# Two-branch attention layer with top-k selection, gating, projection and layer norm

A Trainium2 kernel in raw Bass, and a series of changes to it. Each change is traced through the code, then its result is given.

`schedule()` builds one list, `ORDER`, and the loops on `pe`, `act`, `dve` and `pool` walk it, each taking the stages that concern it. Weight blocks arrive by DMA in three `raw` slots; `act` writes a high part, and `pool` or `dve` subtracts it to get a low part, into four ring slots or two extra ones. Projection jobs on `pe` accumulate three matmul passes in the two banks of `ps_j`, which `act` and `dve` empty, counted by `job_mm`, `job_act` and `job_dve`. Sixteen attention groups, eight for each branch, then go through the stages `S`, `X`, `R`, `TP` and `PV`: scores in `ps_s`, exponentials in `pr`, transposes through `ps_t` into `pt`, and value products in `ps_o`. Counting semaphores order the engines, and the waits are mostly computed from job, group and block numbers.

## The inputs

The reference program's inputs, by name, type and shape:

~~~text
x: float32 [1, 512, 1024]
meta_tokens: float32 [16, 1024]
ln_emb_g: float32 [1024]
ln_emb_b: float32 [1024]
w_in: float32 [1, 1024, 3560]
w_uq: float32 [1, 256, 768]
q_norm_g: float32 [1, 256]
w_ukv: float32 [1, 128, 1024]
kv_norm_g: float32 [1, 128]
rel_bias: float32 [32, 8]
w_out: float32 [1, 1024, 1024]
ln_post_g: float32 [1, 1024]
ln_post_b: float32 [1, 1024]
~~~

## The kernel

This version passes the check below. Parts that the changes do not touch are left out, as marked.

~~~python
import math
from contextlib import ExitStack
import concourse.bass as bass
import concourse.mybir as mybir
import numpy as np
F32 = mybir.dt.float32
F32R = mybir.dt.float32r
BF16 = mybir.dt.bfloat16
ALU = mybir.AluOpType
ACT = mybir.ActivationFunctionType
AX_X = mybir.AxisListType.X
P = 128
D = 1024
DC = D // P
META = 16
NQ = 512
T = META + NQ
QT = NQ // P
TILES = [(4, META), (0, P), (1, P), (2, P), (3, P)]
CUT = (512, 512, 512, 320)
HIGH_BY_DVE = (2, 4, 6)
HEADS = 8
HD = 64
PAIRS = HEADS // 2
ROPE = 32
QL = 256
KVL = 128
TOPK = 128
PICKED = TOPK - META
ROUNDS = PICKED // 8
BUCKETS = 32
ALPHA = 2.0 ** 0.25
LN_EPS = 1e-5
RMS_EPS = 1e-6
SCALE_A = HD ** -0.5
SCALE_B = (HD + ROPE) ** -0.5
SCALE_W = HEADS ** -0.5
MASKED = -float(2.0 ** 100)
FUTURE = -1e38
TAKEN = -3.4e38
QA, KA, VA, GA, QI, KI, WI, CQ, CKV, KPE, GB = 0, 512, 1024, 1536, 2048, 2560, 2624, 2632, 2888, 3016, 3048
CHUNKS = [(128 * j, min(128, T - 128 * j)) for j in range(5)]
NK = [META + 128 * (i + 1) for i in range(QT)]
POFF = [0, 144, 416, 816]
PW = 1344
SOFF = [800, 0, 1024, 272]
UNITS = [[3, 1, 0], [2]]
CO = [0, 512, 912, 1184, 1328]
IOFF = [896, 1024, 512, 0]
IW = 1280
VECW = 656
RING = 4
RAW = 3
BLOCKS = ([("cq", 0), ("cq", 1), ("ckv", 0), ("kpe", 0), ("ki", 0)] + [("qi", p) for p in range(PAIRS)]
          + [("gate", c) for c in range(DC)] + [("uqpe", 0), ("uv", 0), ("uqk", 1)])
BLOCKS += [("va", 0), ("va", 1), ("va", 2), ("va", 3), ("uqk", 3)]
for _p in range(PAIRS):
    BLOCKS += [("qa", _p), ("ka", _p)]
BLOCKS += [("out", g) for g in range(8)]
WIDE = {("cq", 0), ("ckv", 0), ("va", 0), ("va", 2)}
EXTRA = [("out", 4), ("out", 5)]
NB = {b: n for n, b in enumerate(BLOCKS)}
UP = [(("uv", 0), 4), (("uqk", 1), 0), (("uqk", 1), 3), (("uqk", 3), 0)]
SLOT, PREV = [], []
_pos, _owner = 0, {}
for _b in BLOCKS:
    if _b in WIDE and _pos % 2:
        _pos += 1
    if _b in EXTRA:
        SLOT.append(RING + EXTRA.index(_b))
        PREV.append(None)
        continue
    SLOT.append(_pos % RING)
    PREV.append(_owner.get(_pos % RING))
    _owner[_pos % RING] = len(SLOT) - 1
    _pos += 1
LOW_BY_DVE = [b in (("out", 0), ("out", 2), ("out", 4)) for b in BLOCKS]
def last_reader(b):
    kind, n = BLOCKS[b]
    return {"cq": ("cq", 0, 4), "ckv": ("ckv", 0, 4), "kpe": ("ckv", 0, 4), "ki": ("ki", 0, 1),
            "uqpe": ("qpe", 1, 1), "uv": ("kn", 0, 1), "uqk": ("kn", 2 if n == 1 else 3, 1), "va": ("va", n // 2, 4),
            "ka": ("ka", n, 1), "out": ("out", n, 3)}.get(kind, (kind, n, 0))
def schedule():
    order, loaded = [], [0]
    def need(block, extra=0):
        while loaded[0] < len(BLOCKS) and (loaded[0] <= NB[block] or extra):
            prev = PREV[loaded[0]]
            if (prev is not None and ("J",) + last_reader(prev) not in order
                    or BLOCKS[loaded[0]] in EXTRA and ("S", 2 * HEADS - 1) not in order):
                assert loaded[0] > NB[block], (block, BLOCKS[prev])
                break
            extra -= loaded[0] > NB[block]
            order.append(("W", loaded[0]))
            loaded[0] += 1
    def job(kind, n=0, m=0, extra=1):
        block = {"cq": ("cq", 1), "ckv": ("kpe", 0), "ki": ("ki", 0), "qpe": ("uqpe", 0), "uv": ("uv", 0),
                 "qn": UP[n % PAIRS][0], "kn": UP[n % PAIRS][0], "va": ("va", 2 * n + 1)}.get(kind, (kind, n))
        need(block)
        order.append(("J", kind, n, m))
        need(block, extra)
    for t in range(5):
        job("cq", 0, t)
    for t in range(5):
        job("ckv", 0, t)
    order.append(("RMS",))
    job("ki", 0, 0)
    job("ki", 0, 1)
    job("qi", 0)
    job("qi", 1)
    order.append(("LOW", 0))
    job("gate", 0)
    order.append(("LOW", 1))
    rounds = list(range(ROUNDS))
    for h in range(HEADS):
        order.append(("I", h))
        if h in (2, 4):
            job("gate", h // 2)
        if h in (1, 3):
            job("qi", h // 2 + 2)
        if h % 2:
            order.append(("RES", h // 2))
    for c in range(3, DC):
        job("gate", c)
        order.append(("TOPK", rounds.pop(0)))
        if c % 2:
            order.append(("TOPK", rounds.pop(0)))
    for g in range(2):
        job("qpe", g, 0)
        job("qpe", g, 1)
    order.append(("TOPK", rounds.pop(0)))
    for t in range(5):
        job("uv", 0, t)
    order.append(("ZERO",))
    job("qn", 0)
    job("kn", 0, 0)
    job("kn", 0, 1)
    va = [(g, t) for g in range(2) for t in range(5)]
    outs = [(g, t) for g in range(4) for t in range(QT)]
    for g in range(2 * HEADS):
        p = (g % HEADS) // 2
        more = p + 1 < PAIRS
        if g < HEADS:
            jobs = [("va", *va.pop(0)) for _ in range((2, 1, 1, 1, 2, 1, 2, 0)[g])]
            if g % 2 and more:
                jobs = [("qn", p + 1)] + jobs + [("kn", p + 1, 0), ("kn", p + 1, 1)]
            if g == HEADS - 1:
                jobs = [("qa", 0), ("ka", 0, 0), ("ka", 0, 1)]
        elif more:
            jobs = [("ka", p + 1, 0), ("ka", p + 1, 1)] if g % 2 else [("qa", p + 1)]
        else:
            jobs = [("out", *outs.pop(0)) for _ in range(6)]
        order += [("S", g), ("X", g)]
        values = [("PV", g - 2)] if g >= 2 else []
        if g < HEADS - 1:
            order += [("R", g)]
            if g == 0:
                order.append(("TOPK", rounds.pop(0)))
            if jobs[0][0] == "qn":
                job(*jobs.pop(0), extra=0)
            order += values
        elif not more:
            order += values
            job(*jobs.pop(0), extra=0)
            order += [("R", g)]
        else:
            order += [("R", g)]
        if g == HEADS - 1:
            order.append(("BIAS",))
        for j in jobs:
            job(*j, extra=int(j[0] == "out"))
        if HEADS - 1 <= g and more:
            order += values
        if g:
            order.append(("TP", g - 1))
        need(BLOCKS[0], 2)
        if g < HEADS and rounds:
            order.append(("TOPK", rounds.pop(0)))
        if g == HEADS - 3:
            assert not rounds
            order.append(("MASK",))
        if g == 2 * HEADS - 3:
            order += [("MIX", c) for c in (4, 5, 6, 7)]
        if g == 2 * HEADS - 2:
            order += [("MIX", 0), ("MIX", 1)]
    order += [("PV", 2 * HEADS - 2), ("TP", 2 * HEADS - 1), ("MIX", 2)]
    while outs:
        job("out", *outs.pop(0))
    order.append(("PV", 2 * HEADS - 1))
    need(("out", 5))
    order += [("EARLY", 0), ("EARLY", 1), ("MIX", 3)]
    for t in range(QT):
        job("out", 4, t)
        job("out", 5, t)
        order.append(("LNA", t))
        if t:
            order.append(("LNC", t - 1))
        job("out", 6, t)
        job("out", 7, t)
        order.append(("LNB", t))
    order.append(("LNC", QT - 1))
    return order
ORDER = schedule()
JOBS = [s[1:] for s in ORDER if s[0] == "J"]
NJ = {j: n for n, j in enumerate(JOBS)}
EMPTY = {"cq": (1, 0), "ckv": (1, 0), "ki": (2, 2), "qi": (2, 2), "gate": (1, 0), "qpe": (0, 1), "uv": (1, 0),
         "qn": (1, 1), "kn": (1, 1), "va": (1, 0), "qa": (2, 2), "ka": (4, 4), "out": (0, 1)}
BY_ACT, BY_DVE = [0], [0]
for _j in JOBS:
    BY_ACT.append(BY_ACT[-1] + EMPTY[_j[0]][0])
    BY_DVE.append(BY_DVE[-1] + EMPTY[_j[0]][1])
BLOCK_OF = {"cq": lambda n, m: [("cq", 0), ("cq", 1)], "ckv": lambda n, m: [("ckv", 0), ("kpe", 0)],
            "ki": lambda n, m: [("ki", 0)], "qpe": lambda n, m: [("uqpe", 0)], "uv": lambda n, m: [("uv", 0)],
            "qn": lambda n, m: [UP[n][0]], "kn": lambda n, m: [UP[n][0]],
            "va": lambda n, m: [("va", 2 * n), ("va", 2 * n + 1)]}
MIXED = [s[1] for s in ORDER if s[0] == "MIX"]
LAST_JOB = [NJ[last_reader(_b)] for _b in range(len(BLOCKS))]
LAST_IN_JOB = max(n for n, j in enumerate(JOBS) if j[0] != "out")
TOPK_OPS = 2 * QT
def build(nc, x, meta, ln_emb_g, ln_emb_b, rel_bias, ln_post_g, ln_post_b, weights, gains, onehot, cos_t,
          sin_t, out):
    bias_dram = nc.dram_tensor("bias_by_distance", (HEADS, P, VECW), F32, kind="Internal").ap()
    ctx = ExitStack()
    with ctx:
        def sb(name, shape, dt=F32, into=None):
            return (into or ctx).enter_context(nc.sbuf_tensor(name, shape, dt))
        def sem(name):
            return ctx.enter_context(nc.semaphore(name))
# ... lines 228 to 290 left out
        ps_s = ctx.enter_context(nc.psum_tensor("ps_s", [P, 1536], F32))
        ps_t = ctx.enter_context(nc.psum_tensor("ps_t", [P, 1024], F32))
        ps_o = ctx.enter_context(nc.psum_tensor("ps_o", [P, 512], F32))
        ps_j = ctx.enter_context(nc.psum_tensor("ps_j", [P, 2, 512], F32))
# ... lines 295 to 358 left out
        def hbank(c):
            return (ps_s[:, 512:1024], ps_o[:, :], ps_t[:, 512:1024], ps_j[:, 1, :])[c % 4]
        def lbank(k):
            return (ps_s if k % 2 == 0 else ps_t)[:, 0:T]
        def cells(buf, b):
            kind = BLOCKS[b][0]
            rows = {"uv": 7, "uqk": 6 if BLOCKS[b][1] == 1 else 3}.get(kind, DC)
            cols = {"kpe": 72, "ki": HD}.get(kind, P)
            return buf[:, 0:rows, 0:cols]
        def raw_of(b):
            return cells(raw[:, b % RAW, :, :], b)
        def ring_of(high, b):
            buf, slot = (wh if high else wl), SLOT[b]
            if slot >= RING:
                buf, slot = (wxh if high else wxl), slot - RING
            return cells(buf[:, :, slot * P:slot * P + P], b)
        def low_made(eng, b):
            eng.wait_ge(w_low, LOW_BY_DVE[:b + 1].count(False))
            if any(LOW_BY_DVE[:b + 1]):
                eng.wait_ge(w_low_dve, LOW_BY_DVE[:b + 1].count(True))
        def slot_free(eng, b):
            if PREV[b] is not None:
                eng.wait_ge(job_mm, LAST_JOB[PREV[b]] + 1)
            if SLOT[b] >= RING:
                eng.wait_ge(s_neg, 4 * HEADS)
        def low_part(eng, b, done):
            eng.wait_ge(w_high, b + 1)
            slot_free(eng, b)
            eng.tensor_tensor(ring_of(False, b), raw_of(b), ring_of(True, b).bitcast(F32),
                              ALU.subtract).then_inc(done, 1)
        def high_part(act, b):
            act.wait_ge(raw_in[b % RAW], 16 * (b // RAW + 1))
            slot_free(act, b)
            act.activation(ring_of(True, b), raw_of(b), ACT.Copy).then_inc(w_high, 1)
        def q_free(act, kind, n):
            if kind == "qi" and n >= 2:
                act.wait_ge(i_mm, 3 * (2 * n - 2))
            if kind == "qa":
                act.wait_ge(i_mm, 3 * HEADS)
                if n >= 2:
                    act.wait_ge(s_mm, 2 * (HEADS + 2 * n - 2))
        def k_free(act, n):
            if n:
                act.wait_ge(s_mm, 2 * (HEADS + 2 * n))
            else:
                act.wait_ge(s_mm, 2 * HEADS)
                act.wait_ge(job_mm, NJ["kn", PAIRS - 1, 1] + 1)
                act.wait_ge(rope_t, 2)
                act.wait_ge(low_dve, 5)
                act.wait_ge(qpe_in, 32 * PAIRS)
        block = ctx.enter_context(nc.Block())
        @block.sync
        def _(sp):
# ... lines 412 to 415 left out
            sp.dma_start(rb[:, :], rel_bias).then_inc(par_in, 16)
            sp.dma_start(oh_sb, onehot).then_inc(oh_in, 16)
            for b in range(len(BLOCKS)):
                if b >= RAW:
                    low_made(sp, b - RAW)
                sp.dma_start(raw_of(b), cells(weights[b], b)).then_inc(raw_in[b % RAW], 16)
                if b == 3:
                    sp.dma_start(cos_sb[:, :], cos_t).then_inc(tab_in, 16)
                    sp.dma_start(sin_sb[:, :], sin_t).then_inc(tab_in, 16)
                if b == 5:
                    sp.wait_ge(vec_cp, 2)
                    sp.dma_start(bias_dram, vec_sb.unsqueeze(1).broadcast_to((HEADS, P, VECW))).then_inc(vec_out, 16)
                if b == 6:
                    sp.wait_ge(x_t, DC + 1)
                    sp.dma_start(emb_g, ln_emb_g.partition_broadcast(P)).then_inc(emb_in, 16)
                    sp.dma_start(emb_b, ln_emb_b.partition_broadcast(P)).then_inc(emb_in, 16)
            sp.wait_ge(t_mm, 6 * HEADS)
            sp.dma_start(post_g, ln_post_g[0].partition_broadcast(P)).then_inc(post_in, 16)
            sp.dma_start(post_b, ln_post_b[0].partition_broadcast(P)).then_inc(post_in, 16)
            for t in range(QT):
                for s, done in ((slice(CUT[t], D), y_done), (slice(0, CUT[t]), y_pool)):
                    sp.wait_ge(done, t + 1)
                    sp.dma_start(out[0, t * P:(t + 1) * P, s], res[:, t, s]).then_inc(y_out, 16)
            sp.wait_ge(y_out, 2 * 16 * QT)
        @block.gpsimd
        def _(pool):
# ... lines 442 to 455 left out
            for stage, *arg in ORDER:
                if stage == "W":
                    if not LOW_BY_DVE[arg[0]]:
                        low_part(pool, arg[0], w_low)
                elif stage == "RES":
# ... lines 461 to 487 left out
        def _(act):
            def spread_bias(h):
                src = bass.AP(bias_dram.tensor, h * P * VECW, [[VECW - 1, P], [1, T]])
                act.dma_start(bias[:, h, :], src).then_inc(bias_in[h], 16)
            for n in range(6):
                if n < 5:
# ... lines 494 to 520 left out
            for stage, *arg in ORDER:
# ... lines 522 to 524 left out
                elif stage == "J":
# ... lines 526 to 530 left out
                    if kind == "cq":
                        r = CHUNKS[m][1]
                        act.activation(low[0:r, m, 0:QL], bank[0:r, 0:QL], ACT.Copy).then_inc(job_act, 1)
                    elif kind == "ckv":
                        r = CHUNKS[m][1]
                        act.activation(low[0:r, m, QL:QL + 200], bank[0:r, 0:200], ACT.Copy).then_inc(job_act, 1)
                    elif kind == "ki":
                        for v in range(2):
                            act.activation(ki[HD * v:HD * v + HD, v, 264 * m:264 * m + 264], bank[0:HD, 0:264],
                                           ACT.Copy).then_inc(job_act, 1)
                    elif kind in ("qi", "qa"):
                        q_free(act, kind, n)
                        for e in range(2):
                            act.activation(qs[0:HD, n % 2, e, :], bank[HD * e:HD * e + HD, :], ACT.Copy,
                                           scale=SCALE_A).then_inc(job_act, 1)
                    elif kind == "gate":
                        if n == 0:
                            act.wait_ge(vec_out, 16)
                        act.activation(mix[:, n, :], bank, ACT.Silu).then_inc(job_act, 1)
                    elif kind == "uv":
                        r = CHUNKS[m][1]
                        act.activation(v_b[0:r, m, :], bank[0:r, :], ACT.Copy).then_inc(job_act, 1)
                    elif kind == "qn":
                        act.wait_ge(rope_t, n // 2 + 1)
                        if n:
                            act.wait_ge(s_mm, 4 * n)
                        for e in range(2):
                            r = 32 * ((2 * n + e) % 4)
                            act.dma_start(q_b[HD:HD + 32, e, :], qpe[r:r + 32, n // 2, :]).then_inc(qpe_in, 16)
                        act.activation(q_b[0:HD, 0, :], bank[0:HD, :], ACT.Copy).then_inc(job_act, 1)
                    elif kind == "kn":
                        if n:
                            act.wait_ge(s_mm, 4 * n)
                        act.activation(k_b[0:HD, 0, 264 * m:264 * m + 264], bank[0:HD, 0:264],
                                       ACT.Copy).then_inc(job_act, 1)
                    elif kind == "va":
                        r = CHUNKS[m][1]
# ... lines 568 to 570 left out
                        act.activation(v_a[0:r, m, 256 * n:256 * n + 256], bank[0:r, 0:256],
                                       ACT.Copy).then_inc(job_act, 1)
                    elif kind == "ka":
                        k_free(act, n)
                        for e in range(2):
                            for v in range(2):
                                act.activation(ks[HD * v:HD * v + HD, e, v, 264 * m:264 * m + 264],
                                               bank[HD * e:HD * e + HD, 0:264], ACT.Copy).then_inc(job_act, 1)
                elif stage == "BIAS":
                    act.wait_ge(vec_out, 16)
                    act.wait_ge(s_mm, 2 * HEADS)
                    act.wait_ge(job_mm, NJ["kn", PAIRS - 1, 1] + 1)
                    act.wait_ge(rope_t, 2)
                    act.wait_ge(low_dve, 5)
# ... lines 585 to 605 left out
                elif stage == "I":
                    h = arg[0]
                    for u in range(3):
                        act.wait_ge(i_mm, 3 * h + u + 1)
                        if h >= 2:
                            act.wait_ge(i_add, 4 * (h - 1))
                        elif h == 0 and u == 0:
                            act.wait_ge(low_t, 4)
                        w = (512, 512, 256)[u]
                        act.activation(pr[:, h % 2, 512 * u:512 * u + w], ps_s[:, 512 * u:512 * u + w],
                                       ACT.Relu).then_inc(i_relu, 1)
                elif stage == "X":
                    g = arg[0]
                    k = g % 2
                    if HEADS <= g < 2 * HEADS - 1:
                        spread_bias(g - HEADS + 1)
                    for n, i in enumerate(UNITS[0] + UNITS[1]):
                        act.wait_ge(s_neg, 2 * g + (1 if n < 3 else 2))
                        if n == 0 and 2 <= g <= HEADS:
                            act.wait_ge(t_mm, 3 * (g - 1))
                        if n == 0 and g >= 2:
                            act.wait_ge(r_done, 2 * (g - 1))
                        if n == 0 and g < 2:
                            act.wait_ge(i_add, 4 * HEADS)
                        dst = pr[:, k, POFF[i]:POFF[i] + NK[i]]
                        src = ps_s[:, SOFF[i]:SOFF[i] + NK[i]] if g < HEADS else dst
                        act.activation(dst, src, ACT.Exp, bias=nm[:, k, n:n + 1],
                                       scale=SCALE_B if g < HEADS else 1.0,
                                       accum_out=den[:, k, n:n + 1]).then_inc(e_done, 1)
                elif stage == "TP":
                    g = arg[0]
                    k = g % 2
                    act.wait_ge(t_mm, 3 * g + 1)
                    if g >= 2:
                        act.wait_ge(o_mm, g - 1)
                    act.activation(pt[:, k, 0:512], ps_t[:, 0:512], ACT.Copy).then_inc(t_act, 1)
                    act.wait_ge(t_mm, 3 * g + 3)
                    act.activation(pt[:, k, CO[2] + META:CO[2] + META + 256], ps_t[:, 0:256], ACT.Copy)
                    act.activation(pt[:, k, CO[3] + META:CO[3] + META + P], ps_t[:, 256:384],
                                   ACT.Copy).then_inc(t_act, 1)
                elif stage == "MIX":
                    c = arg[0]
                    act.wait_ge(o_mix, PAIRS + 1 + c if c < 4 else c - 3)
                    act.wait_ge(job_mm, LAST_IN_JOB + 1)
                    act.activation(hh[:, c, 0:NQ], mix[:, c, :], ACT.Copy).then_inc(mix_h, 1)
                elif stage == "LNB":
                    t = arg[0]
                    act.wait_ge(stats, 5 + t + 1)
                    act.activation(rstd[:, t:t + 1], mv[:, t, 1:2], ACT.Sqrt, bias=eps_ln[:, 0:1]).then_inc(root, 1)
# ... lines 655 to 660 left out
        def _(dve):
# ... lines 662 to 664 left out
            for n in range(6):
                if n < 5:
                    t, r = TILES[n]
                    src = x_meta if t == 4 else res[:, t, :]
                    dve.wait_ge(x_in[t], 16)
                    dve.bn_stats(st[0:r, t, 0, :], src[0:r, 0:512]).then_inc(bn_s, 1)
                    dve.bn_stats(st[0:r, t, 1, :], src[0:r, 512:1024]).then_inc(bn_s, 1)
                if n:
                    u, q = TILES[n - 1]
# ... lines 674 to 702 left out
            for stage, *arg in ORDER:
                if stage == "W":
                    if LOW_BY_DVE[arg[0]]:
                        low_part(dve, arg[0], w_low_dve)
                elif stage == "J":
# ... lines 708 to 711 left out
                        dve.wait_ge(job_mm, j + 1)
                    if kind in ("cq", "ckv"):
                        r, k, w = CHUNKS[m][1], int(kind == "ckv"), (KVL if kind == "ckv" else QL)
                        a = low[0:r, m, QL * k:QL * k + w]
                        dve.wait_ge(job_act, BY_ACT[j + 1])
                        if kind == "cq" and m == 0:
                            dve.wait_ge(made, 6)
                        if k or m:
                            dve.wait_ge(ssq, 5 * k + m)
                        dve.tensor_tensor_reduce(tmp[0:r, 1, 0:w], a, a, 1.0, 0.0, ALU.mult, ALU.add,
                                                 sq[0:r, k, m:m + 1]).then_inc(ssq, 1)
                    elif kind == "ki":
                        dve.wait_ge(job_act, BY_ACT[j + 1])
                        s = slice(264 * m, 264 * m + 264)
                        for v in range(2):
                            dve.tensor_tensor(ki[HD - HD * v:P - HD * v, v, s], bank[0:HD, 0:264],
                                              ki[HD * v:HD * v + HD, v, s].bitcast(F32),
                                              ALU.subtract).then_inc(job_dve, 1)
                    elif kind in ("qi", "qa"):
                        for e in range(2):
                            dve.wait_ge(job_act, BY_ACT[j] + e + 1)
                            dve.scalar_tensor_tensor(out=qs[HD:P, n % 2, e, :], in0=bank[HD * e:HD * e + HD, :],
                                                     scalar=SCALE_A, in1=qs[0:HD, n % 2, e, :].bitcast(F32),
                                                     op0=ALU.mult, op1=ALU.subtract).then_inc(job_dve, 1)
                    elif kind == "qpe":
                        tab = sin_sb if m else cos_sb
                        dve.wait_ge(tab_in, 32)
                        if n and not m:
                            dve.wait_ge(rope_t, n)
                        dve.tensor_tensor(tmp[:, m, :], bank, tab[:, META:T], ALU.mult).then_inc(job_dve, 1)
                        if m:
                            dve.wait_ge(job_dve, BY_DVE[j + 1])
                            dve.tensor_tensor(qpe[:, n, :], tmp[:, 0, :], tmp[:, 1, :], ALU.add).then_inc(rope_t, 1)
                    elif kind == "qn":
                        if n:
                            dve.wait_ge(s_mm, 4 * n)
                        dve.tensor_copy(q_b[0:HD, 1, :], bank[HD:P, :]).then_inc(job_dve, 1)
                    elif kind == "kn":
                        if n:
                            dve.wait_ge(s_mm, 4 * n)
                        dve.tensor_copy(k_b[0:HD, 1, 264 * m:264 * m + 264], bank[HD:P, 0:264]).then_inc(job_dve, 1)
                    elif kind == "ka":
                        s = slice(264 * m, 264 * m + 264)
                        for e in range(2):
                            dve.wait_ge(job_act, BY_ACT[j] + 2 * e + 2)
                            for v in range(2):
                                dve.tensor_tensor(ks[HD - HD * v:P - HD * v, e, v, s],
                                                  bank[HD * e:HD * e + HD, 0:264],
                                                  ks[HD * v:HD * v + HD, e, v, s].bitcast(F32),
                                                  ALU.subtract).then_inc(job_dve, 1)
                    elif kind == "out":
                        y = res[:, m, 256 * (n % 4):256 * (n % 4) + 256]
                        if n == 0:
                            dve.wait_ge(res_done, 2 * m + 2)
                        if n < 4:
                            dve.scalar_tensor_tensor(out=y, in0=y, scalar=ALPHA, in1=bank[:, 0:256], op0=ALU.mult,
                                                     op1=ALU.add).then_inc(job_dve, 1)
                        else:
                            dve.wait_ge(job_dve, BY_DVE[NJ["out", n - 4, m] + 1])
                            dve.tensor_tensor(y, y, bank[:, 0:256], ALU.add).then_inc(job_dve, 1)
                elif stage == "RMS":
                    dve.wait_ge(root, 7)
                    dve.reciprocal(rq[:, :, :], rq[:, :, :]).then_inc(ssq, 1)
                    dve.wait_ge(ssq, 11)
                    for t, (_, r) in enumerate(CHUNKS):
                        for k, (a, b) in enumerate([(0, QL), (QL, QL + KVL)]):
                            dve.tensor_scalar(low[0:r, t, a:b], low[0:r, t, a:b], rq[0:r, k, t:t + 1], None,
                                              ALU.mult).then_inc(ssq, 1)
# ... lines 780 to 883 left out
                elif stage == "PV" and arg[0] % 2:
                    g = arg[0]
                    c = (g // 2 + 4) % 8
                    dve.wait_ge(o_mm, g + 1)
                    dve.wait_ge(job_act, BY_ACT[NJ["gate", c, 0] + 1])
                    dve.tensor_tensor(mix[:, c, :], ps_o[:, :], mix[:, c, :], ALU.mult).then_inc(o_mix, 1)
                elif stage == "MIX":
# ... lines 891 to 918 left out
        def _(pe):
# ... lines 920 to 939 left out
            def passes(dst, weights, states, rows, flip=False, ready=None, part=(True, True)):
                (wa, wb), (ha, hb) = weights, states
                n, count = 0, 3 * len(rows)
                for r in rows:
                    if ready:
                        ready(r)
                    for w, h in ((wa, ha), (wa, hb), (wb, ha)):
                        a, b = (h(r), w(r)) if flip else (w(r), h(r))
                        last = pe.matmul(dst, a, b, start=n == 0 and part[0], stop=n == count - 1 and part[1])
                        n += 1
                return last
            def both(high, low_, f):
                return (lambda r: f(high, r)), (lambda r: f(low_, r))
            def output_part(n, m, start, end):
                high, low_, s = wh, wl, SLOT[NB["out", n]] * P
                if s >= RING * P:
                    high, low_, s = wxh, wxl, s - RING * P
                base = 4 if n < 4 else 0
                def ready(i):
                    pe.wait_ge(mix_h, MIXED.index(base + i) + 1)
                    pe.wait_ge(mix_l, MIXED.index(base + i) + 1)
                dst = ps_j[:, NJ["out", n, m] % 2, 0:256].rearrange("p (a n) -> p a n", a=2)
                return passes(dst, both(high, low_, lambda x, i: x[:, 2 * i:2 * i + 2, s:s + P]),
                              both(hh, hl, lambda x, i: x[:, base + i, m * P:m * P + P]), range(start, end),
                              flip=True, ready=ready if n in (0, 4, 5) and m == 0 else None, part=(start == 0, end == 4))
            for stage, *arg in ORDER:
                if stage == "EARLY":
                    n = 4 + arg[0]
                    j = NJ["out", n, 0]
                    pe.wait_ge(w_high, NB["out", n] + 1)
                    low_made(pe, NB["out", n])
                    pe.wait_ge(job_act, BY_ACT[j - 1])
                    pe.wait_ge(job_dve, BY_DVE[j - 1])
                    output_part(n, 0, 0, 3)
                elif stage == "J":
# ... lines 975 to 981 left out
                    if j >= 2:
                        pe.wait_ge(job_act, BY_ACT[j - 1])
                        if BY_DVE[j - 1]:
                            pe.wait_ge(job_dve, BY_DVE[j - 1])
# ... lines 986 to 1040 left out
                elif stage == "I":
                    h = arg[0]
                    if h == 0:
                        n = NJ["ki", 0, 1] + 1
                        pe.wait_ge(job_act, BY_ACT[n])
                        pe.wait_ge(job_dve, BY_DVE[n])
                        pe.wait_ge(low_act, 3)
                        pe.wait_ge(low_dve, 3)
                    if h % 2 == 0:
                        n = NJ["qi", h // 2, 0] + 1
                        pe.wait_ge(job_act, BY_ACT[n])
                        pe.wait_ge(job_dve, BY_DVE[n])
                    for u, tiles in enumerate([[3], [2, 0], [1]]):
# ... lines 1054 to 1062 left out
                elif stage == "S":
# ... lines 1064 to 1066 left out
                    if g < HEADS and e == 0:
                        n = NJ["kn", p, 1] + 1
                        pe.wait_ge(job_act, BY_ACT[n])
                        pe.wait_ge(job_dve, BY_DVE[n])
                        pe.wait_ge(qpe_in, 32 * (p + 1))
                        if p == 0:
                            pe.wait_ge(low_dve, 5)
                    if g >= HEADS and e == 0:
                        n = max(NJ["ka", p, 1], NJ["qa", p, 0]) + 1
                        pe.wait_ge(job_act, BY_ACT[n])
                        pe.wait_ge(job_dve, BY_DVE[n])
                        if p == 0:
# ... lines 1079 to 1104 left out
                elif stage == "TP":
                    g = arg[0]
                    src = pr[:, g % 2, :]
                    pe.wait_ge(scaled, 4 * g + 4)
                    if g == 0:
# ... lines 1110 to 1113 left out
                    for i in range(QT):
                        last = pe.transpose(ps_t[:, i * P:(i + 1) * P], src[:, POFF[i]:POFF[i] + P], ident[:, :])
                    last.then_inc(t_mm, 1)
                    if g:
                        pe.wait_ge(t_dve, g)
                    for i in range(1, QT):
                        pe.transpose(ps_t[:, 512 + (i - 1) * P:512 + i * P], src[:, POFF[i] + P:POFF[i] + 2 * P],
                                     ident[:, :])
                    for i in range(QT):
                        a = POFF[i] + P * (i + 1)
                        last = pe.transpose(ps_t[0:META, 896 + 32 * i:928 + 32 * i], src[96:P, a:a + META],
                                            ident[96:P, 96:P])
                    last.then_inc(t_mm, 1)
                    pe.wait_ge(t_act, 2 * g + 1)
                    for n, (i, j) in enumerate([(2, 2), (3, 2), (3, 3)]):
                        a = POFF[i] + P * j
                        last = pe.transpose(ps_t[:, n * P:(n + 1) * P], src[:, a:a + P], ident[:, :])
                    last.then_inc(t_mm, 1)
                elif stage == "PV":
                    g = arg[0]
                    h, e, k = g % HEADS, g % 2, g % 2
                    v = v_b if g < HEADS else v_a
                    if g == 0:
                        pe.wait_ge(wi_cp, 1)
                        pe.wait_ge(job_act, BY_ACT[NJ["uv", 0, 4] + 1])
                    if g == HEADS:
                        pe.wait_ge(job_act, BY_ACT[NJ["va", 1, 4] + 1])
                    if e == 0 and g:
                        pe.wait_ge(o_mix, g // 2)
                    pe.wait_ge(t_act, 2 * g + 2)
                    pe.wait_ge(t_dve, g + 1)
                    for j, (t0, r) in enumerate(CHUNKS):
                        q0 = max(0, P * j - META)
                        last = pe.matmul(ps_o[HD * e:HD * e + HD, q0:NQ], v[0:r, j, HD * h:HD * h + HD],
                                         pt[0:r, k, CO[j]:CO[j] + NQ - q0], start=j == 0, stop=j == 4)
                    last.then_inc(o_mm, 1)
def weight_blocks(w_in, w_uq, w_ukv, w_out):
    got = np.zeros((len(BLOCKS), P, DC, P), np.float32)
    win = w_in[0].reshape(DC, P, -1).transpose(1, 0, 2)
    wout = w_out[0].reshape(DC, P, -1).transpose(1, 0, 2)
    wuq = w_uq[0].reshape(2, P, HEADS, HD + ROPE).transpose(1, 0, 2, 3)
    wukv = w_ukv[0].reshape(P, HEADS, 2 * HD)
    swap = [*range(ROPE // 2, ROPE), *range(ROPE // 2)]
    for b, (kind, n) in enumerate(BLOCKS):
        if kind == "kpe":
            got[b, :, :, 0:32] = win[:, :, KPE:KPE + 32]
# ... lines 1160 to 1183 left out
def tables():
    half = BUCKETS // 2
    k = np.arange(VECW)
    dist = np.maximum(np.where(k <= T, NK[-1] - P - k, NK[-1] - P + VECW - k), 0)
    far = half + (np.log(np.maximum(dist, 1).astype(np.float32) / np.float32(half))
                  / np.float32(math.log(128 / half)) * np.float32(BUCKETS - half)).astype(np.int32)
    bucket = np.where(dist < half, dist, np.minimum(far, BUCKETS - 1))
    onehot = (np.arange(BUCKETS)[:, None] == bucket[None, :]).astype(np.float32)
    freq = np.float32(10000.0) ** (-np.arange(0, ROPE, 2, dtype=np.float32) / np.float32(ROPE))
    ang = np.arange(T, dtype=np.float32)[None, :] * freq.astype(np.float32)[:, None]
    cos, sin = np.cos(ang), np.sin(ang)
    return onehot, np.tile(np.concatenate([cos, cos]), (4, 1)), np.tile(np.concatenate([-sin, sin]), (4, 1))
NAMES = ["x", "meta_tokens", "ln_emb_g", "ln_emb_b", "rel_bias", "ln_post_g", "ln_post_b"]
def kernel(**inputs):
# ... lines 1198 to 1207 left out
    args = [nc.dram_tensor(n, a.shape, mybir.dt.from_np(a.dtype), kind="ExternalInput").ap()
            for n, a in arrays.items()]
    out = nc.dram_tensor("out", (1, NQ, D), F32, kind="ExternalOutput").ap()
# ... lines 1211 to 1214 left out
~~~

## The check

Each version is built for the chip and then run in the instruction-level simulator with its race detector on. The run must end, and the outputs must be finite and agree with the reference within bounds. A version can fail by a data race (a PSUM bank conflict among them), a semaphore race, a deadlock, NaN or inf, wrong values, a read of memory that it has not written, or a refusal by the build. The simulator fills memory that was never written with NaN and refuses most reads of bytes that still belong to an earlier tile.

## Change 1, to the kernel above

~~~diff
--- before.py
+++ after.py
@@ -102,11 +102,15 @@
         job("cq", 0, t)
     for t in range(5):
         job("ckv", 0, t)
+        if t in (1, 4):
+            order.append(("RES", t // 4))
     order.append(("RMS",))
     job("ki", 0, 0)
     job("ki", 0, 1)
     job("qi", 0)
+    order.append(("RES", 2))
     job("qi", 1)
+    order.append(("RES", 3))
     order.append(("LOW", 0))
     job("gate", 0)
     order.append(("LOW", 1))
@@ -117,12 +121,10 @@
             job("gate", h // 2)
         if h in (1, 3):
             job("qi", h // 2 + 2)
-        if h % 2:
-            order.append(("RES", h // 2))
     for c in range(3, DC):
         job("gate", c)
         order.append(("TOPK", rounds.pop(0)))
-        if c % 2:
+        if c == 5:
             order.append(("TOPK", rounds.pop(0)))
     for g in range(2):
         job("qpe", g, 0)
@@ -142,7 +144,7 @@
         if g < HEADS:
             jobs = [("va", *va.pop(0)) for _ in range((2, 1, 1, 1, 2, 1, 2, 0)[g])]
             if g % 2 and more:
-                jobs = [("qn", p + 1)] + jobs + [("kn", p + 1, 0), ("kn", p + 1, 1)]
+                jobs = [("qn", p + 1), ("kn", p + 1, 0), ("kn", p + 1, 1)] + jobs
             if g == HEADS - 1:
                 jobs = [("qa", 0), ("ka", 0, 0), ("ka", 0, 1)]
         elif more:
@@ -166,23 +168,28 @@
             order += [("R", g)]
         if g == HEADS - 1:
             order.append(("BIAS",))
+        between = [] if HEADS <= g and more and g % 2 == 0 else [jobs.pop()]
         for j in jobs:
             job(*j, extra=int(j[0] == "out"))
-        if HEADS - 1 <= g and more:
+        if g:
+            order.append(("TP", g - 1))
+        for j in between:
+            job(*j, extra=int(j[0] == "out"))
+        if HEADS - 1 <= g and (more or g == HEADS - 1):
             order += values
         if g:
-            order.append(("TP", g - 1))
+            order.append(("TQ", g - 1))
         need(BLOCKS[0], 2)
         if g < HEADS and rounds:
             order.append(("TOPK", rounds.pop(0)))
-        if g == HEADS - 3:
+        if g == HEADS - 2:
             assert not rounds
             order.append(("MASK",))
         if g == 2 * HEADS - 3:
             order += [("MIX", c) for c in (4, 5, 6, 7)]
         if g == 2 * HEADS - 2:
             order += [("MIX", 0), ("MIX", 1)]
-    order += [("PV", 2 * HEADS - 2), ("TP", 2 * HEADS - 1), ("MIX", 2)]
+    order += [("TP", 2 * HEADS - 1), ("PV", 2 * HEADS - 2), ("TQ", 2 * HEADS - 1), ("MIX", 2)]
     while outs:
         job("out", *outs.pop(0))
     order.append(("PV", 2 * HEADS - 1))
@@ -425,7 +432,7 @@
                 if b == 5:
                     sp.wait_ge(vec_cp, 2)
                     sp.dma_start(bias_dram, vec_sb.unsqueeze(1).broadcast_to((HEADS, P, VECW))).then_inc(vec_out, 16)
-                if b == 6:
+                if b == 4:
                     sp.wait_ge(x_t, DC + 1)
                     sp.dma_start(emb_g, ln_emb_g.partition_broadcast(P)).then_inc(emb_in, 16)
                     sp.dma_start(emb_b, ln_emb_b.partition_broadcast(P)).then_inc(emb_in, 16)
@@ -639,6 +646,9 @@
                     if g >= 2:
                         act.wait_ge(o_mm, g - 1)
                     act.activation(pt[:, k, 0:512], ps_t[:, 0:512], ACT.Copy).then_inc(t_act, 1)
+                elif stage == "TQ":
+                    g = arg[0]
+                    k = g % 2
                     act.wait_ge(t_mm, 3 * g + 3)
                     act.activation(pt[:, k, CO[2] + META:CO[2] + META + 256], ps_t[:, 0:256], ACT.Copy)
                     act.activation(pt[:, k, CO[3] + META:CO[3] + META + P], ps_t[:, 256:384],
@@ -1124,6 +1134,9 @@
                         last = pe.transpose(ps_t[0:META, 896 + 32 * i:928 + 32 * i], src[96:P, a:a + META],
                                             ident[96:P, 96:P])
                     last.then_inc(t_mm, 1)
+                elif stage == "TQ":
+                    g = arg[0]
+                    src = pr[:, g % 2, :]
                     pe.wait_ge(t_act, 2 * g + 1)
                     for n, (i, j) in enumerate([(2, 2), (3, 2), (3, 3)]):
                         a = POFF[i] + P * j
~~~

The change rewrites parts of `schedule()`, moving `RES`, `TOPK`, `MASK` and several jobs, loads `emb_g` and `emb_b` earlier, and splits a `TQ` stage off `TP`. Two things are to be checked: whether `ORDER` holds each `PV` entry exactly once, the one emitted around `g == HEADS - 1` included, and whether every wait on `t_mm`, `t_act` and `o_mm` is met with `PV` between `TP` and `TQ`.

For `g` equal to 7, `p` is 3 and `more` is False, so `elif not more:` runs `order += values` with `values` equal to `[("PV", 5)]`. Further down, `if HEADS - 1 <= g and (more or g == HEADS - 1):` is true for the same 7 and appends `values` again. `ORDER` therefore holds `("PV", 5)` twice, the second time behind the job `("ka", 0, 1)`. No other group passes both of these lines.

The waits around the second entry are met, but too early. On `pe`, `t_act` of 12 and `t_dve` of 6 were reached for the first entry, and `e` of 1 skips the wait on `o_mix`, so five matmuls write partitions 64 to 127 of `ps_o` again. On `dve`, `dve.wait_ge(o_mm, g + 1)` asks for 6, which the first entry already posted. `dve` reads all 128 partitions of `ps_o` while `pe` writes that bank, and nothing orders the two.

A further fault is that `mix[:, 6, :]` is multiplied twice; the unordered read comes first, since it feeds that second product.

Verdict: it fails with a data race.

Result: the version failed with a data race.

~~~text
PsumBankConflict: PSUM bank conflict (core 0): DVE READ(ps_o) and the earlier PE WRITE(ps_o) both use PSUM bank 5, partitions 64-95, and nothing orders them: the earlier instruction is PE instruction #1306 and engine DVE is only synchronized with PE instructions through #1302. Two engines may not access one 2048-byte PSUM bank within the same 32-partition quadrant at the same time, reads included and whether or not their bytes overlap (here partitions 64-127 on PE and 0-127 on DVE): the bank is one single-ported RAM per partition and the hardware does not arbitrate. On trn2 the NEFF runs to completion and NRT reports TRAINIUM_NC_ERROR_TYPE_PSUM_COLLISION (NRT_EXEC_COMPLETED_WITH_ERR, code 1004), a colliding read can return corrupted data and a colliding Activation or DVE write is mostly dropped; measured for every pairing of a PE write, an Activation read or write and a DVE read or write in one block, clean across quadrants and across banks. Order the two with a semaphore wait, or put them on different banks. (neuron-cc's scheduler fences such pairs, in a pass concourse does not run; Tile serializes the accesses to each PSUM bank.)
[cut]
~~~

## Change 2, to the kernel above

~~~diff
--- before.py
+++ after.py
@@ -74,7 +74,7 @@
     PREV.append(_owner.get(_pos % RING))
     _owner[_pos % RING] = len(SLOT) - 1
     _pos += 1
-LOW_BY_DVE = [b in (("out", 0), ("out", 2), ("out", 4)) for b in BLOCKS]
+LOW_BY_DVE = [n >= NB["qa", 1] and b not in (("out", 1), ("out", 3)) for n, b in enumerate(BLOCKS)]
 def last_reader(b):
     kind, n = BLOCKS[b]
     return {"cq": ("cq", 0, 4), "ckv": ("ckv", 0, 4), "kpe": ("ckv", 0, 4), "ki": ("ki", 0, 1),
@@ -728,8 +728,8 @@
                                               ki[HD * v:HD * v + HD, v, s].bitcast(F32),
                                               ALU.subtract).then_inc(job_dve, 1)
                     elif kind in ("qi", "qa"):
+                        dve.wait_ge(job_act, BY_ACT[j + 1])
                         for e in range(2):
-                            dve.wait_ge(job_act, BY_ACT[j] + e + 1)
                             dve.scalar_tensor_tensor(out=qs[HD:P, n % 2, e, :], in0=bank[HD * e:HD * e + HD, :],
                                                      scalar=SCALE_A, in1=qs[0:HD, n % 2, e, :].bitcast(F32),
                                                      op0=ALU.mult, op1=ALU.subtract).then_inc(job_dve, 1)
@@ -751,9 +751,9 @@
                             dve.wait_ge(s_mm, 4 * n)
                         dve.tensor_copy(k_b[0:HD, 1, 264 * m:264 * m + 264], bank[HD:P, 0:264]).then_inc(job_dve, 1)
                     elif kind == "ka":
+                        dve.wait_ge(job_act, BY_ACT[j + 1])
                         s = slice(264 * m, 264 * m + 264)
                         for e in range(2):
-                            dve.wait_ge(job_act, BY_ACT[j] + 2 * e + 2)
                             for v in range(2):
                                 dve.tensor_tensor(ks[HD - HD * v:P - HD * v, e, v, s],
                                                   bank[HD * e:HD * e + HD, 0:264],
~~~

The change gives `dve` the low parts of all blocks from `("qa", 1)` on except `("out", 1)` and `("out", 3)`, and makes its `qi`, `qa` and `ka` jobs wait once for all copies. Two things are to be checked: whether `low_made` counts `w_low` and `w_low_dve` correctly for every block, and whether each wait `dve` makes in `low_part` is met by steps earlier in `ORDER`.

`BLOCKS` has 41 entries, and `NB["qa", 1]` is 27. The new list is True for 27 to 33, 35 and 37 to 40, twelve blocks, and False for 29. `pool` takes the False blocks and `dve` the True ones at their `W` entries, in rising order. For `("out", 0)`, number 33, `low_made` asks for `w_low` of 27 and `w_low_dve` of 7, which are all parts of blocks 0 to 33. Every prefix adds up, since `LOW_BY_DVE[:b + 1]` is the list that assigned the work.

In `low_part`, `dve` waits for `w_high`. `act` posts it in `high_part` from a `raw` slot that `sp` refills after `low_made` of block `b - RAW`, an earlier `W`. `slot_free` asks for the last job of the former owner, and `need` appends a `W` only once that job is in `order`: block 27 follows `("va", 1, 4)`. Blocks 37 and 38 stand behind `("S", 15)`, and `dve` already makes the `s_neg` wait for 37.

The `qi`, `qa` and `ka` jobs now wait for 2, 2 and 4 copies. `q_free` and `k_free` ask for no `job_dve`, so the copies of a job do not wait there for its own subtractions.

Verdict: it passes the check.

Result: the version passed the check.

## Change 3, to the kernel above

~~~diff
--- before.py
+++ after.py
@@ -166,13 +166,16 @@
             order += [("R", g)]
         if g == HEADS - 1:
             order.append(("BIAS",))
+        if g >= HEADS - 1:
+            need(BLOCKS[0], 2)
         for j in jobs:
             job(*j, extra=int(j[0] == "out"))
         if HEADS - 1 <= g and more:
             order += values
         if g:
             order.append(("TP", g - 1))
-        need(BLOCKS[0], 2)
+        if g < HEADS - 1:
+            need(BLOCKS[0], 2)
         if g < HEADS and rounds:
             order.append(("TOPK", rounds.pop(0)))
         if g == HEADS - 3:
~~~

The change places the call `need(BLOCKS[0], 2)` ahead of the loop over the remaining jobs in groups from `HEADS - 1` on and leaves it after `TP` in earlier groups. Two things are to be checked: whether the `job_mm` and `s_neg` counts that `slot_free` awaits come from steps ahead of each moved `W`, and whether every later `need` finds its block loaded or loadable without tripping its assertion.

Wherever it is called, `need` appends a `W` over a former owner only when `("J",) + last_reader(prev)` is in `order`. In group 7 the moved call follows the job `("qa", 0)`. Block 28 takes the slot of `("uqk", 3)`, last read by `("kn", 3, 1)` in group 5, and block 29 that of `("qa", 0)`, so both `job_mm` counts come from jobs ahead. Blocks 37 and 38 have no owner and need `s_neg` of 32. They are held until `("S", 15)` is in `order`, and the call in group 15 puts them behind `S`, `X` and `R` of that group; `("X", 15)` itself awaits 32.

In the moved call the assertion compares with `NB[BLOCKS[0]]`, which is 0, and cannot trip. Group 6 ends with 28 blocks loaded, and the calls in groups 7 to 14 bring this to 30, 31, 32, 33, 34, 35, 36 and 37. Block 27 is needed in group 8, 28 in 9, 29 in 10, 30 in 11, 31 in 12, 32 in 13, 33 and 34 in 14, 35 in 15, and 36 to 40 after the loop. Each was appended in an earlier group, so every later `need` finds its block.

Verdict: it passes the check.

Result: the version passed the check.

## Change 4, to the kernel above

~~~diff
--- before.py
+++ after.py
@@ -182,7 +182,7 @@
             order += [("MIX", c) for c in (4, 5, 6, 7)]
         if g == 2 * HEADS - 2:
             order += [("MIX", 0), ("MIX", 1)]
-    order += [("PV", 2 * HEADS - 2), ("TP", 2 * HEADS - 1), ("MIX", 2)]
+    order += [("TP", 2 * HEADS - 1), ("PV", 2 * HEADS - 2), ("TQ", 2 * HEADS - 1), ("MIX", 2)]
     while outs:
         job("out", *outs.pop(0))
     order.append(("PV", 2 * HEADS - 1))
~~~

The change puts the last `TP` ahead of `("PV", 2 * HEADS - 2)` in `schedule()` and adds a `TQ` entry after that `PV`. Two things are to be checked: whether the last `TP` can finish on every engine with only the `o_mm`, `t_act` and `t_dve` counts produced before it, and whether the engine loops do all required transposes and copies given how they treat `TQ`.

`("PV", 13)` is appended in group 15, ahead of these entries, so `o_mm` reaches 14 before the last `TP`. On `act`, `("TP", 15)` waits for `o_mm` of `g - 1`, which is 14; the count guards `pt[:, 1, :]`, which `PV` 13 read. On `pe` it waits for `t_dve` of 15, one for each of `TP` 0 to 14, and for `t_act` of 31. Those fifteen stages give 30, and the first copy of `("TP", 15)`, made after `t_mm` of 46, gives the next. `("PV", 14)` contributes to none of these counts.

`("PV", 14)` then needs `o_mix` of 7, from the odd `PV` 1 to 13, and `t_act` of 30 and `t_dve` of 15. It reads `pt[:, 0, :]` and writes `ps_o`, while `TP` 15 on `pe` and `act` uses `ps_t` and `pt[:, 1, :]`. The printed `TP` branches still hold all three increments of `t_mm` and both of `t_act`, the last three transposes and their copies included. `("PV", 15)` therefore finds its `t_act` of 32 without any work under `TQ`, and `("MIX", 2)` finds `o_mix` of 7.

Verdict: it passes the check.

Result: the version passed the check.

## Change 5, on top of change 3

~~~diff
--- before.py
+++ after.py
@@ -724,9 +724,9 @@
                         dve.tensor_tensor_reduce(tmp[0:r, 1, 0:w], a, a, 1.0, 0.0, ALU.mult, ALU.add,
                                                  sq[0:r, k, m:m + 1]).then_inc(ssq, 1)
                     elif kind == "ki":
-                        dve.wait_ge(job_act, BY_ACT[j + 1])
                         s = slice(264 * m, 264 * m + 264)
                         for v in range(2):
+                            dve.wait_ge(job_act, BY_ACT[j] + v + 1)
                             dve.tensor_tensor(ki[HD - HD * v:P - HD * v, v, s], bank[0:HD, 0:264],
                                               ki[HD * v:HD * v + HD, v, s].bitcast(F32),
                                               ALU.subtract).then_inc(job_dve, 1)
~~~

The change replaces the single `job_act` wait of the `ki` job on `dve` with one wait per half, each for one more copy by `act`. Two things are to be checked: whether each `job_act` count covers the half of `ki` that the following subtraction reads, and whether `act` and `dve` stay apart in the quadrants of the `ps_j` bank that both read.

Before the first `ki` job `BY_ACT[j]` is 10, from five `cq` and five `ckv` copies. `act` posts 11 after writing `ki[0:64, 0, 0:264]` and 12 after `ki[64:128, 1, 0:264]`. The subtraction with `v` of 0 waits for 11 and reads the first of these; the one with `v` of 1 waits for 12 and reads the second. The queue of `act` is FIFO, so each count covers its subtrahend.

The other input is the bank. Both copies on `act` read `bank[0:HD, 0:264]`, and both subtractions read the same 64 partitions; only the places in `ki` differ with `v`. At count 11 the first copy is done and the second is free to run. `dve` then starts its subtraction with `v` of 0 and reads partitions 0 to 63 of that `ps_j` bank while `act` reads them too, and no wait stands between the two reads. The Trainium skill's page "PSUM — Partial Sum Buffer" states that two engines on one bank and quadrant collide even when both only read, with wrong data as the usual effect.

Verdict: it fails with a data race.

Result: the version failed with a data race.

~~~text
PsumBankConflict: PSUM bank conflict (core 0): DVE READ(ps_j) and the earlier Activation READ(ps_j) both use PSUM bank 6, partitions 0-31, and nothing orders them: the earlier instruction is Activation instruction #46 and engine DVE is only synchronized with Activation instructions through #45. Two engines may not access one 2048-byte PSUM bank within the same 32-partition quadrant at the same time, reads included and whether or not their bytes overlap (here partitions 0-63 on Activation and 0-63 on DVE): the bank is one single-ported RAM per partition and the hardware does not arbitrate. On trn2 the NEFF runs to completion and NRT reports TRAINIUM_NC_ERROR_TYPE_PSUM_COLLISION (NRT_EXEC_COMPLETED_WITH_ERR, code 1004), a colliding read can return corrupted data and a colliding Activation or DVE write is mostly dropped; measured for every pairing of a PE write, an Activation read or write and a DVE read or write in one block, clean across quadrants and across banks. Order the two with a semaphore wait, or put them on different banks. (neuron-cc's scheduler fences such pairs, in a pass concourse does not run; Tile serializes the accesses to each PSUM bank.)
[cut]
~~~

## Change 6, on top of change 3

~~~diff
--- before.py
+++ after.py
@@ -756,8 +756,8 @@
                     elif kind == "ka":
                         s = slice(264 * m, 264 * m + 264)
                         for e in range(2):
-                            dve.wait_ge(job_act, BY_ACT[j] + 2 * e + 2)
                             for v in range(2):
+                                dve.wait_ge(job_act, BY_ACT[j] + 2 * e + v + 1)
                                 dve.tensor_tensor(ks[HD - HD * v:P - HD * v, e, v, s],
                                                   bank[HD * e:HD * e + HD, 0:264],
                                                   ks[HD * v:HD * v + HD, e, v, s].bitcast(F32),
~~~

The change moves the `job_act` wait of the `ka` job on `dve` into the inner loop, so each subtraction waits for one more copy by `act`. Two things are to be checked: whether `act` and `dve` stay apart in the quadrants of the `ps_j` bank that both read, and whether `BY_ACT[j] + 2 * e + v + 1` covers the part of `ks` each subtraction reads.

In a `ka` job `act` makes four copies, and for each `e` both values of `v` read `bank[HD * e:HD * e + HD, 0:264]`. The subtractions on `dve` read the same slice. Thus `e` of 0 puts four reads on partitions 0 to 63 and `e` of 1 puts four on 64 to 127. For `("ka", 0, 0)`, `BY_ACT[j]` is 59. The first subtraction waits for 60, which `act` posts after the copy with `e` and `v` of 0. The copy with `v` of 1, whose completion would post 61, reads the same partitions of the same `ps_j` bank, and no count holds it and the subtraction apart.

The counts do cover the subtrahends: `2 * e + v + 1` is the place of copy `(e, v)` among the four, `act` works in order, and `ks[HD * v:HD * v + HD, e, v, s]` has landed when it is reached.

The fault is thus the bank alone. The Trainium skill's page "PSUM — Partial Sum Buffer" reports a ScalarE read beside a VectorE read in one bank and quadrant as a collision on the chip.

Verdict: it fails with a data race.

Result: the version failed with a data race.

~~~text
PsumBankConflict: PSUM bank conflict (core 0): DVE READ(ps_j) and the earlier Activation READ(ps_j) both use PSUM bank 6, partitions 0-31, and nothing orders them: the earlier instruction is Activation instruction #206 and engine DVE is only synchronized with Activation instructions through #205. Two engines may not access one 2048-byte PSUM bank within the same 32-partition quadrant at the same time, reads included and whether or not their bytes overlap (here partitions 0-63 on Activation and 0-63 on DVE): the bank is one single-ported RAM per partition and the hardware does not arbitrate. On trn2 the NEFF runs to completion and NRT reports TRAINIUM_NC_ERROR_TYPE_PSUM_COLLISION (NRT_EXEC_COMPLETED_WITH_ERR, code 1004), a colliding read can return corrupted data and a colliding Activation or DVE write is mostly dropped; measured for every pairing of a PE write, an Activation read or write and a DVE read or write in one block, clean across quadrants and across banks. Order the two with a semaphore wait, or put them on different banks. (neuron-cc's scheduler fences such pairs, in a pass concourse does not run; Tile serializes the accesses to each PSUM bank.)
[cut]
~~~

## Change 7, to the kernel above

~~~diff
--- before.py
+++ after.py
@@ -753,8 +753,8 @@
                     elif kind == "ka":
                         s = slice(264 * m, 264 * m + 264)
                         for e in range(2):
-                            dve.wait_ge(job_act, BY_ACT[j] + 2 * e + 2)
                             for v in range(2):
+                                dve.wait_ge(job_act, BY_ACT[j] + 2 * e + v + 1)
                                 dve.tensor_tensor(ks[HD - HD * v:P - HD * v, e, v, s],
                                                   bank[HD * e:HD * e + HD, 0:264],
                                                   ks[HD * v:HD * v + HD, e, v, s].bitcast(F32),
~~~

The change makes `dve` wait on `job_act` before every subtraction of a `ka` job, one count at a time, instead of once per value of `e`. Two things are to be checked: whether each count guarantees that the copy into `ks` used as the subtrahend has landed, and whether the reads of `bank` by `act` and `dve` never meet in the same quadrants.

`act` fills `ks` in the order `(e, v)` of (0, 0), (0, 1), (1, 0), (1, 1), with one `job_act` increment each. Before `("ka", 0, 0)` the count is 59, so these copies post 60, 61, 62 and 63, and the four subtractions wait for exactly these numbers. The engine's queue is FIFO, so when a count is reached, the copy into `ks[HD * v:HD * v + HD, e, v, s]` that serves as subtrahend has landed.

The minuend is read from PSUM. The index `v` does not appear in `bank[HD * e:HD * e + HD, 0:264]`, on `act` or on `dve`. Count 60 says that the copy (0, 0) is done; the copy (0, 1) then reads partitions 0 to 63 once more. Released by 60, `dve` reads partitions 0 to 63 of that same bank of `ps_j` for its first subtraction, and the wait for 61 comes only after it. The two reads have no order.

By the Trainium skill's page "PSUM — Partial Sum Buffer", the hardware does not arbitrate between two engines in one bank and quadrant, reads against reads included. The race is real on the chip as well.

Verdict: it fails with a data race.

Result: the version failed with a data race.

~~~text
PsumBankConflict: PSUM bank conflict (core 0): DVE READ(ps_j) and the earlier Activation READ(ps_j) both use PSUM bank 6, partitions 0-31, and nothing orders them: the earlier instruction is Activation instruction #204 and engine DVE is only synchronized with Activation instructions through #203. Two engines may not access one 2048-byte PSUM bank within the same 32-partition quadrant at the same time, reads included and whether or not their bytes overlap (here partitions 0-63 on Activation and 0-63 on DVE): the bank is one single-ported RAM per partition and the hardware does not arbitrate. On trn2 the NEFF runs to completion and NRT reports TRAINIUM_NC_ERROR_TYPE_PSUM_COLLISION (NRT_EXEC_COMPLETED_WITH_ERR, code 1004), a colliding read can return corrupted data and a colliding Activation or DVE write is mostly dropped; measured for every pairing of a PE write, an Activation read or write and a DVE read or write in one block, clean across quadrants and across banks. Order the two with a semaphore wait, or put them on different banks. (neuron-cc's scheduler fences such pairs, in a pass concourse does not run; Tile serializes the accesses to each PSUM bank.)
[cut]
~~~
